# A change to a kernel

A Trainium2 kernel in raw Bass. Each change is traced through the code before it is run; then its result is given, and at the end why.

## The inputs

From the reference program:

~~~python
D_MODEL = 1024
BATCH = 1
SEQ = 512
DEPTH = 2
N_MIXERS = 2
N_POOL_LAYERS = (DEPTH + 1) // 2
N_SGU_LAYERS = DEPTH // 2
POOL_WINDOWS = (2, 4, 8, 16)
POOL_GROUPS = 4
POOL_WIDTH = D_MODEL
POOL_GROUP_DIM = POOL_WIDTH // POOL_GROUPS
SGU_CHUNK = 128
SGU_HEADS = 4
SGU_WIDTH = 2 * D_MODEL
SGU_HEAD_DIM = SGU_WIDTH // SGU_HEADS
N_EXPERTS = 64
TOP_K = 8
N_GROUPS = 8
TOPK_GROUPS = 4
EXPERT_DIM = D_MODEL // 4
SHARED_DIM = EXPERT_DIM
ROUTED_SCALE = 2.5
EXPERT_BLOCK = 128
DEEPNORM_ALPHA = (2 * DEPTH) ** 0.25
DEEPNORM_BETA = (8 * DEPTH) ** -0.25
LN_EPS = 1e-5
kernel_name = "hybrid_pool_sgu_moe_deepnorm"
_drawn_inputs = setup_inputs
def setup_inputs(seed: int = 0) -> dict:
    key = jax.random.key(seed)
    keys = iter(jax.random.split(key, 32))
    def nrm(shape, scale):
        return jax.random.normal(next(keys), shape, jnp.float32) * scale
    beta = DEEPNORM_BETA
    return {
        "x": nrm((BATCH, SEQ, D_MODEL), 1.0),
        "pool_w_in": nrm((N_POOL_LAYERS, D_MODEL, POOL_WIDTH), D_MODEL ** -0.5),
        "pool_w_grp": nrm((N_POOL_LAYERS, POOL_GROUPS, POOL_GROUP_DIM, POOL_GROUP_DIM), POOL_GROUP_DIM ** -0.5),
        "pool_scale": 1.0 + nrm((N_POOL_LAYERS, POOL_WIDTH), 0.1),
        "pool_w_out": nrm((N_POOL_LAYERS, POOL_WIDTH, D_MODEL), beta * POOL_WIDTH ** -0.5),
        "sgu_w_in": nrm((N_SGU_LAYERS, D_MODEL, 2 * SGU_WIDTH), D_MODEL ** -0.5),
        "sgu_b_in": nrm((N_SGU_LAYERS, 2 * SGU_WIDTH), 0.02),
        "sgu_ln_g": 1.0 + nrm((N_SGU_LAYERS, SGU_WIDTH), 0.1),
        "sgu_ln_b": nrm((N_SGU_LAYERS, SGU_WIDTH), 0.02),
        "sgu_w_s": nrm((N_SGU_LAYERS, SGU_HEADS, SGU_CHUNK, SGU_CHUNK), SGU_CHUNK ** -0.5),
        "sgu_b_s": 1.0 + nrm((N_SGU_LAYERS, SGU_HEADS, SGU_CHUNK), 0.1),
        "sgu_w_out": nrm((N_SGU_LAYERS, SGU_WIDTH, D_MODEL), beta * SGU_WIDTH ** -0.5),
        "ln_mix_g": 1.0 + nrm((DEPTH, D_MODEL), 0.1),
        "ln_mix_b": nrm((DEPTH, D_MODEL), 0.02),
        "moe_w_router": nrm((DEPTH, D_MODEL, N_EXPERTS), D_MODEL ** -0.5),
        "moe_router_bias": nrm((DEPTH, N_EXPERTS), 0.01),
        "moe_w_gate": nrm((DEPTH, N_EXPERTS, D_MODEL, EXPERT_DIM), D_MODEL ** -0.5),
        "moe_w_up": nrm((DEPTH, N_EXPERTS, D_MODEL, EXPERT_DIM), D_MODEL ** -0.5),
        "moe_w_down": nrm((DEPTH, N_EXPERTS, EXPERT_DIM, D_MODEL), beta * EXPERT_DIM ** -0.5),
        "moe_sh_gate": nrm((DEPTH, D_MODEL, SHARED_DIM), D_MODEL ** -0.5),
        "moe_sh_up": nrm((DEPTH, D_MODEL, SHARED_DIM), D_MODEL ** -0.5),
        "moe_sh_down": nrm((DEPTH, SHARED_DIM, D_MODEL), beta * SHARED_DIM ** -0.5),
        "ln_ffn_g": 1.0 + nrm((DEPTH, D_MODEL), 0.1),
        "ln_ffn_b": nrm((DEPTH, D_MODEL), 0.02),
    }
def setup_inputs(seed=0):
    import zlib
    import numpy as np
    out = dict(_drawn_inputs(seed))
    spreads = {}
    factors = {'sgu_b_in': 3.479, 'sgu_ln_b': 4.292}
    for name, (base, spread) in spreads.items():
        noise = np.random.default_rng([zlib.crc32(name.encode()), seed]).standard_normal(out[name].shape)
        drawn = base * np.exp(spread * noise) if base else spread * noise
        out[name] = __import__('jax').numpy.asarray(drawn.astype(out[name].dtype))
    for name, factor in factors.items():
        out[name] = (out[name] * factor).astype(out[name].dtype)
    return out
~~~

## The kernel

This version passes the check below. Parts that the changes do not touch are left out, as marked.

~~~python
from contextlib import ExitStack
import concourse.bass as bass
from concourse import mybir
ALU = mybir.AluOpType
# ... lines 5 to 10 stand in the diff
BANK = 512
CAP = 112
RING = 12
AHEAD = 5
ROWS = 4
WAYS = 4
# ... lines 17 to 26 left out
def hybrid_trunk(nc, x, pool_w_in, pool_w_grp, pool_scale, pool_w_out, sgu_w_in, sgu_b_in, sgu_ln_g, sgu_ln_b,
                 sgu_w_s, sgu_b_s, sgu_w_out, ln_mix_g, ln_mix_b, moe_w_router, moe_router_bias, moe_w_gate,
                 moe_w_up, moe_w_down, moe_sh_gate, moe_sh_up, moe_sh_down, ln_ffn_g, ln_ffn_b, out):
    _, S, D = x.shape
    DEPTH, E, _, F = moe_w_gate.shape
    T = S // P
    K = D // P
    J = F // P
# ... lines 35 to 38 left out
    SW = sgu_w_in.shape[2] // 2
    KS = SW // P
    HEADS = sgu_w_s.shape[1]
    ALPHA = (2 * DEPTH) ** 0.25
    HALF = D // 2
# ... lines 44 to 53 stand in the diff
        def sb(name, shape, dt=F32):
            return ctx.enter_context(nc.sbuf_tensor(name, shape, dt))
# ... lines 56 to 63 stand in the diff
        ones = sb("ones", [P, P])
# ... lines 65 to 69 left out
        scale_col = sb("scale_col", [P, K])
# ... lines 71 to 75 left out
        mv = sb("mv", [P, T, 2])
        std = sb("std", [P, T])
        rstd = sb("rstd", [P, T])
# ... lines 79 to 84 stand in the diff
            for d in dims:
                n *= d
            assert at + n <= WORK
            v = work[:, at:at + n]
            if len(dims) == 2:
                v = v.rearrange("p (a b) -> p a b", a=dims[0])
            if len(dims) == 3:
                v = v.rearrange("p (a b c) -> p a b c", a=dims[0], b=dims[1])
            return v, at + n
        gain_shift, end = area(0, 2, D)
        ZP = 16 + S
        z_pad, at = area(end, 2, ZP)
# ... lines 97 to 103 stand in the diff
        v_bias, at = area(at, 2, 256)
        wsT, at = area(at, HEADS, P)
        ws_sum, at = area(at, HEADS, P)
        bs_row, at = area(at, HEADS, P)
        ws_raw, _ = area(T * SW, HEADS, P)
        xg, at = area(end, WAYS, D)
        xgT, at = area(at, 2, K, CAP)
        sil, at = area(at, 2, J * CAP)
        hT, at = area(at, 2, J, CAP)
        y_at = at
        y_sb, at = area(at, WAYS, D)
        onehot, at = area(at, 2, T, CAP)
        slot_no, at = area(at, CAP)
        table, at = area(at, T, E * 3)
        posm, at = area(at, T, E)
        sh_sil, at = area(at, J, S)
        sh_hT, at = area(at, J, S)
        slots, at = area(at, E * 3)
# ... lines 122 to 139 left out
        gsum, r_at = area(r_at, T)
# ... lines 141 to 146 stand in the diff
        small = sem("small")
        rows_used = sem("rows_used")
        x_in = sem("x_in")
        gain_in = sem("gain_in")
        dve_step = sem("dve_step")
# ... lines 152 to 158 stand in the diff
        u_ps, u_sb, sp_ps, gated_ok = map(sem, ("u_ps", "u_sb", "sp_ps", "gated_ok"))
        names = ("mix_ps mix_res "
                 "x1_stored table_ok shg_ps sh_sil_ok sh_h_ok shy_ps base_ok "
                 "o_w o_onehot o_idx_ps o_idx o_gath o_gathered o_t o_xgt_a o_xgt_b o_h o_silu o_hok o_y o_ya o_yb o_scat o_scattered o_done").split()
        L = [{n: sem(f"{n}_{l}") for n in names} for l in range(DEPTH)]
        onehot_ok, idx_ps, idx_ok, t_ps, xgt_a, xgt_b, h_ps, silu_ok, h_ok, y_ps, ya, yb = map(
            sem, ("onehot_ok", "idx_ps", "idx_ok", "t_ps", "xgt_a", "xgt_b", "h_ps", "silu_ok", "h_ok", "y_ps", "ya", "yb"))
        gathered = [sem(f"gathered{i}") for i in range(WAYS)]
        scattered = [sem(f"scattered{i}") for i in range(WAYS)]
        rows_in = [sem(f"rows_in{i}") for i in range(ROWS)]
        logit_ps, score_ok, chosen_ok, pos_ps, slots_ok, zeroed = map(
# ... lines 170 to 180 stand in the diff
            return count(i, r, WAYS, 16) + 16 + l * 16 * (E // WAYS)
        def wait_scattered(eng, l):
            for b in range(WAYS):
                eng.wait_ge(scattered[b], 16 * (E // WAYS) * (l + 1))
        def gate_up_view(place):
            return ring[:, place, :].rearrange("p (c f) -> p c f", c=K)
        def down_view(place):
            return ring[:, place, :].rearrange("p (j d) -> p j d", j=J)
# ... lines 189 to 196 stand in the diff
                        yield "w", pool_w_in[0][:, u * 256:(u + 1) * 256].rearrange("(p c) f -> p c f", c=K)
                    yield "w", pool_w_grp[0].rearrange("g (k p) d -> p (g k) d", p=P)
                    for u in range(4):
                        yield "r", pool_w_out[0][u * 256:(u + 1) * 256, :].rearrange("(k p) d -> p k d", p=P)
                else:
                    for u in list(range(8, 16)) + list(range(8)):
# ... lines 203 to 230 stand in the diff
                sp.dma_start(ring[:, place, :], src).then_inc(landed[place], 16)
            def load_gate_up(l, i, r):
                wait(sp, h_ps, nth(l, i, r) - WAYS + 1)
                load(l, i, r, 0, moe_w_gate)
                load(l, i, r, 1, moe_w_up)
            def load_down(l, i, r):
                wait(sp, y_ps, nth(l, i, r) - WAYS + 1)
                load(l, i, r, 2, moe_w_down)
            def load_rows(l):
                wait_scattered(sp, l)
                sp.wait_ge(L[l]["o_done"], 1)
                picks = picked_dram[l].rearrange("(t p k) d -> t p (k d)", t=T, k=TOP)
                for n in range(T * TOP // 2):
                    g = l * T * TOP // 2 + n
                    wait(sp, rows_used, (g - ROWS + 1 if n >= ROWS else 0))
# ... lines 246 to 268 stand in the diff
                    i = body * WAYS
# ... lines 270 to 300 left out
        def _(pool):
# ... lines 302 to 348 left out
            for l in range(DEPTH):
# ... lines 350 to 352 left out
                else:
# ... lines 354 to 357 left out
                    for u in range(8):
# ... lines 359 to 362 left out
                        if u == 1:
                            pool.wait_ge(ws_in, 32)
                            gp.affine_select(out=ws_raw, in_=ws_raw, compare_op=ALU.is_ge, fill=0.0, base=0,
                                             pattern=[[0, HEADS], [-1, P]], channel_multiplier=1).then_inc(ws_cut, 1)
                    pool.wait_ge(sp_ps, KS)
                    load_gain_shift(ln_mix_g[l], ln_mix_b[l])
                for t in range(T):
                    pool.wait_ge(norm_done, 2 * l * T + t + 1)
                    pool.dma_start(x1_dram[l][t * P:(t + 1) * P, :], x_tok[:, t, :]).then_inc(s["x1_stored"], 16)
# ... lines 372 to 426 left out
        def _(act):
            sc = nc.scalar
            chain = [0]
            def link(ins):
                chain[0] += 1
                ins.then_inc(act_step, 1)
                act.wait_ge(act_step, chain[0])
            with nc.allow_non_contiguous_dma(reason="per-channel columns, a few hundred numbers"):
                act.dma_start(scale_col[:, :], pool_scale[0].rearrange("(k p) -> p k", p=P)).then_inc(small, 16)
                act.dma_start(sgu_cols[:, 0, :], sgu_b_in[0, 0:SW].rearrange("(k p) -> p k", p=P)).then_inc(small, 16)
# ... lines 437 to 442 left out
            SMALL_ALL = 16 * (5 + DEPTH)
# ... lines 444 to 451 stand in the diff
                    if q == 0 and t == 0:
                        act.wait_ge(consts, 11)
                    sc.activation(std[:, t:t + 1], mv[:, t, 1:2], ACT.Sqrt, bias=eps[:, 0:1]).then_inc(norm_std, 1)
            def silu(l, i, r):
                g = nth(l, i, r)
                act.wait_ge(h_ps, g + 1)
# ... lines 458 to 465 left out
            def y_half(l, i, r):
                g, b = nth(l, i, r), r % WAYS
                act.wait_ge(y_ps, g + 1)
# ... lines 469 to 471 left out
                sc.activation(y_sb[0:CAP, b, 0:HALF], ps[2][0:CAP, :], ACT.Copy,
# ... lines 473 to 480 stand in the diff
                            act.wait_ge(small, SMALL_ALL)
# ... lines 482 to 496 stand in the diff
                    act.wait_ge(wsum_ps, 1)
                    sc.activation(ws_sum[:, :, :], ps[7][:, :].rearrange("p (h n) -> p h n", h=HEADS), ACT.Copy).then_inc(wsum_ok, 1)
                    for u in range(8):
                        for t in range(T):
# ... lines 501 to 506 stand in the diff
                                act.wait_ge(v_var, t + 1)
                                sc.activation(std[:, t:t + 1], mv[:, t, 1:2], ACT.Sqrt, bias=eps[:, 0:1]).then_inc(v_std, 1)
                        act.wait_ge(u_ps, j + 1)
                        if j == 0:
# ... lines 511 to 516 stand in the diff
                sc.activation(scores.rearrange("p t e -> p (t e)"), ps[6][:, 0:T * E], ACT.Sigmoid).then_inc(score_ok, 1)
                act.wait_ge(s["shg_ps"], 1)
                for j in range(J):
                    sc.activation(sh_sil[:, j, :], ps[j][:, :], ACT.Silu).then_inc(s["sh_sil_ok"], 1)
# ... lines 521 to 539 left out
                with act.If(n_most > CAP):
                    with act.Fori(0, E) as e:
                        n_e = act.value_load(counts_i[0:1, bass.ds(e, 1)], min_val=0, max_val=S)
                        with act.If(n_e > CAP):
                            for p in range(PASSES - 1):
# ... lines 545 to 552 left out
                                sc.activation(y_sb[0:CAP, 0, 0:HALF], ps[2][0:CAP, :], ACT.Copy,
                                              scale=slots[0:CAP, bass.ds(e * 3 + 2, 1)]).then_inc(s["o_ya"], 1)
# ... lines 555 to 559 left out
                            act.sem_inc(s["o_ya"], PASSES - 1)
# ... lines 561 to 566 stand in the diff
            ve = nc.vector
            chain = [0]
            def link(ins):
                chain[0] += 1
                ins.then_inc(dve_step, 1)
# ... lines 572 to 580 stand in the diff
                ve.bn_aggr(mv[:, t, :], stats[:, t, 0:2, :].rearrange("p a b -> p (a b)")).then_inc(norm_var, 1)
            def norm_apply(q, t):
# ... lines 583 to 593 stand in the diff
                ve.tensor_tensor(onehot[:, r % 2, :, :], slot_no.unsqueeze(1).to_broadcast([P, T, CAP]),
# ... lines 595 to 670 left out
            def place_tokens(l):
                s = L[l]
                dve.wait_ge(pos_ps, l + 1)
                flat = posm.rearrange("p t e -> p (t e)")
# ... lines 675 to 682 left out
            for g, w in enumerate(WINDOWS):
                m = ve.tensor_scalar(edge[:, g, :], edge[:, g, :], 1.0 / w, float(w), ALU.max, ALU.mult)
# ... lines 685 to 692 stand in the diff
                        z = z_pad[:, j % 2, :]
# ... lines 694 to 698 left out
                        link(ve.tensor_tensor(a[:, 16:32], a[:, 16:32], edge[:, g, :], ALU.mult))
                        m = ve.scalar_tensor_tensor(out=pooled[:, j, :], in0=a[:, 16:], scalar=1.0 / WINDOWS[g],
# ... lines 701 to 706 stand in the diff
                        for t in range(T):
# ... lines 708 to 743 stand in the diff
                    norm_stats(2 * l, t)
# ... lines 745 to 790 left out
                with dve.If(n_most > CAP):
                    wait_scattered(dve, l)
                    dve.wait_ge(ya, E * (l + 1))
                    with dve.Fori(0, E) as e:
# ... lines 795 to 824 left out
                            dve.sem_inc(s["o_yb"], PASSES - 1)
# ... lines 826 to 831 stand in the diff
                        n = t * (TOP // 2) + k
# ... lines 833 to 841 left out
        def _(pe):
            te = nc.tensor
            def turn(q):
                for t in range(T):
                    if q > 0:
                        pe.wait_ge(norm_done, (q - 1) * T + t + 1)
                    if t >= 2:
# ... lines 849 to 863 stand in the diff
                wait(pe, idx_ok, g)
# ... lines 865 to 892 left out
            def down(l, i, r):
# ... lines 894 to 904 left out
                m.then_inc(y_ps, 1)
            pe.wait_ge(consts, 11)
            for l in range(DEPTH):
                s = L[l]
                if l == 0:
# ... lines 910 to 918 stand in the diff
                            if 2 * g + jd >= 2:
                                pe.wait_ge(grp_sb, 2 * g + jd - 1)
                            for k in range(2):
                                m = te.matmul(ps[4 + jd][:, :], w[:, g, k, jd * P:(jd + 1) * P], pooled[:, 2 * g + k, :],
                                              start=(k == 0), stop=(k == 1))
# ... lines 924 to 943 stand in the diff
                    for h in range(HEADS):
                        m = te.transpose(ps[6][:, h * P:(h + 1) * P], ws_raw[:, h, :], ident[:, :])
                    m.then_inc(ws_ps, 1)
                    pe.wait_ge(ws_ok, 1)
# ... lines 948 to 960 stand in the diff
# ... lines 961 to 963 left out
                        if j >= 2:
                            pe.wait_ge(gated_ok, j - 1)
                        for t in range(T):
# ... lines 967 to 998 stand in the diff
                    pe.wait_ge(small, 16 * (5 + DEPTH))
                for t in range(T):
                    for c in range(K):
                        m = te.matmul(ps[6][:, t * E:(t + 1) * E], xT[:, c, t * P:(t + 1) * P], wr[:, l, c, :],
                                      start=(c == 0), stop=(c == K - 1))
# ... lines 1004 to 1010 stand in the diff
                                          start=(c == 0), stop=(c == K - 1))
                    m.then_inc(s["shg_ps"], 1)
                pe.wait_ge(score_ok, l + 1)
                pe.wait_ge(chosen_ok, l + 1)
                for t in range(T):
                    for b in range(t + 1):
                        te.matmul(ps[6][:, t * E:(t + 1) * E], before[:, :] if b == t else ones[:, :], chosen[:, b, :],
                                  start=(b == 0), stop=(b == t))
# ... lines 1019 to 1025 stand in the diff
                        n = 2 * t + h
# ... lines 1027 to 1031 left out
                        m.then_inc(s["shy_ps"], 1)
# ... lines 1033 to 1105 left out
def kernel(**inputs):
# ... lines 1107 to 1112 left out
    for name in _INS:
        a = _np.ascontiguousarray(inputs[name])
        arrays[f"in_{name}_dram"] = a
        args.append(nc.dram_tensor(f"in_{name}_dram", a.shape, _mybir.dt.from_np(a.dtype), kind="ExternalInput").ap())
    args.append(nc.dram_tensor("out_0_dram", tuple(inputs["x"].shape), _mybir.dt.float32, kind="ExternalOutput").ap())
# ... lines 1118 to 1120 left out
~~~

## The check

Each version is built for the chip and then run in the instruction-level simulator with its race detector on. The run must end, and the outputs must be finite and agree with the reference within bounds. A version can fail by a data race, a semaphore race, a deadlock, NaN or inf, wrong values, a read of memory that it has not written, or a refusal by the build. The simulator fills memory that was never written with NaN and refuses most reads of bytes that still belong to an earlier tile.

## Change 1, to the kernel above

~~~diff
--- before.py
+++ after.py
@@ -5,6 +5,7 @@
 ACT = mybir.ActivationFunctionType
 AX = mybir.AxisListType
 F32 = mybir.dt.float32
+F32R = mybir.dt.float32r
 U32 = mybir.dt.uint32
 I32 = mybir.dt.int32
 P = 128
@@ -44,10 +45,23 @@
     PASSES = -(-S // CAP)
     assert D == 1024 and S == 512 and F == 256 and E == 64 and SW == 2048 and RING == 3 * WAYS
     UNIT = 2 * D
+    LAG = 4
     LAST_BODY = (E - AHEAD) // WAYS
-    MIX_UNITS = (4 + 1 + 4 + 3, 8 + 8 + 8 + 3)
-    MIX_BASE = (0, MIX_UNITS[0] + 3 * E)
-    MOE_BASE = (MIX_UNITS[0], MIX_BASE[1] + MIX_UNITS[1])
+    RAW = (3, 4, 5, 0, 1, 2)
+    RAW_UNITS = (4 + 1 + 4, 8 + 8 + 8)
+    GROUP_UNIT = 4
+    OUT_UNITS = (4, 8)
+    SPLITS = (8, 24)
+    raw_at, moe_base, loaded = {}, [], [0] * RING
+    for l in range(DEPTH):
+        for m in range(RAW_UNITS[l]):
+            loaded[RAW[m % len(RAW)]] += 1
+            raw_at[l, m] = RAW[m % len(RAW)], 16 * loaded[RAW[m % len(RAW)]]
+        moe_base.append(list(loaded))
+        for u in range(3 * (E + 1)):
+            loaded[u % RING] += 1
+    split_units = [(l, m) for l in range(DEPTH) for m in range(RAW_UNITS[l]) if (l, m) != (0, GROUP_UNIT)]
+    split_no = {unit: n for n, unit in enumerate(split_units)}
     x1_dram = [nc.dram_tensor(f"mixed_rows_{l}", [S, D], F32, kind="Internal").ap() for l in range(DEPTH)]
     picked_dram = [nc.dram_tensor(f"picked_rows_{l}", [S * TOP, D], F32, kind="Internal").ap() for l in range(DEPTH)]
     with ExitStack() as ctx:
@@ -56,8 +70,14 @@
         def sem(name):
             return ctx.enter_context(nc.semaphore(name))
         ps = [ctx.enter_context(nc.psum_tensor(f"ps{i}", [P, BANK], F32)) for i in range(8)]
+        def alias(name, at, shape):
+            return nc.alloc_sbuf_tensor_at(name, shape, F32R, offset=at)
+        def next_place():
+            return -(-nc.sbuf_base // 32) * 32
+        ring_at = next_place()
         ring = sb("ring", [P, RING, UNIT])
         x_tok = sb("x_tok", [P, T, D])
+        xT_at = next_place()
         xT = sb("xT", [P, K, S])
         ident = sb("ident", [P, P])
         before = sb("before", [P, P])
@@ -79,6 +99,7 @@
         counts_i = sb("counts_i", [P, E], I32)
         most_i = sb("most_i", [P, 1], I32)
         WORK = 18432
+        work_at = next_place()
         work = sb("work", [P, WORK])
         def area(at, *dims):
             n = 1
@@ -97,7 +118,7 @@
         win_a, at = area(at, ZP)
         win_b, at = area(at, ZP)
         pooled, at = area(at, K, S)
-        pool_yT, at = area(at, K, S)
+        yT_at, at = at, at + 2 * K * S
         edge, at = area(at, len(WINDOWS), 16)
         v_tok, at = area(0, T, SW)
         gT, at = area(at, KS, S)
@@ -141,6 +162,14 @@
         grec, r_at = area(r_at, T)
         most, r_at = area(r_at, 1)
         assert r_at <= end_rows
+        xT_high = alias("xT_high", xT_at, [P, K, S])
+        xT_low = alias("xT_low", ring_at + 4 * UNIT * 6, [P, K, S])
+        w_high = [alias(f"w_high{i}", ring_at + 4 * UNIT * (8 + 2 * i), [P, UNIT]) for i in range(2)]
+        w_low = [alias(f"w_low{i}", ring_at + 4 * UNIT * (9 + 2 * i), [P, UNIT]) for i in range(2)]
+        yT_high = alias("yT_high", work_at + 4 * yT_at, [P, K, S])
+        yT_low = alias("yT_low", work_at + 4 * (yT_at + K * S), [P, K, S])
+        gT_high = alias("gT_high", work_at + 4 * T * SW, [P, KS, S])
+        gT_low = alias("gT_low", work_at, [P, T, SW])
         landed = [sem(f"landed{i}") for i in range(RING)]
         consts = sem("consts")
         const_step = sem("const_step")
@@ -152,7 +181,9 @@
         act_step = sem("act_step")
         out_stored = sem("out_stored")
         carrier = sem("carrier")
-        z_ps, z_sb, pooled_ok, grp_ps, grp_sb = map(sem, ("z_ps", "z_sb", "pooled_ok", "grp_ps", "grp_sb"))
+        high_ok, low_ok = sem("high_ok"), sem("low_ok")
+        out_used = sem("out_used")
+        z_ps, z_sb, pooled_ok, grp_ps, grp_hi, grp_sb = map(sem, ("z_ps", "z_sb", "pooled_ok", "grp_ps", "grp_hi", "grp_sb"))
         bias_in = [sem("bias_in0"), sem("bias_in1")]
         v_ps, v_add, v_sb, v_var, v_std, v_ok = map(sem, ("v_ps", "v_add", "v_sb", "v_var", "v_std", "v_ok"))
         ws_in, ws_cut, ws_ps, ws_ok, wsum_ps, wsum_ok = map(sem, ("ws_in", "ws_cut", "ws_ps", "ws_ok", "wsum_ps", "wsum_ok"))
@@ -170,11 +201,23 @@
             sem, ("logit_ps", "score_ok", "chosen_ok", "pos_ps", "slots_ok", "zeroed"))
         norm_var, norm_std, norm_done = map(sem, ("norm_var", "norm_std", "norm_done"))
         x_turned, xT_a, xT_b = map(sem, ("x_turned", "xT_a", "xT_b"))
-        def landed_count(n):
-            return 16 * (n // RING + 1)
         def expert_unit(l, i, r, k):
-            n = MOE_BASE[l] + 3 * r + k
-            return n % RING, i * 4 + landed_count(n)
+            u = 3 * (r + 1) + k
+            place = u % RING
+            return place, i * 4 + 16 * (moe_base[l][place] + u // RING + 1)
+        def wait_split_used(eng, n):
+            l, m = split_units[n]
+            q = m - (RAW_UNITS[l] - OUT_UNITS[l])
+            if q >= OUT_UNITS[l] - 2:
+                eng.wait_ge(L[l]["mix_ps"], 2 * T)
+            elif q >= 0:
+                eng.wait_ge(out_used, l * (OUT_UNITS[0] - 2) + q + 1)
+            elif l == 0:
+                eng.wait_ge(z_ps, 2 * m + 2)
+            elif m < 8:
+                eng.wait_ge(v_ps, T * (m + 1))
+            else:
+                eng.wait_ge(u_ps, 2 * (m - 8) + 2)
         def nth(l, i, r):
             return count(i, r) + l * E
         def uses(l, i, r):
@@ -189,8 +232,6 @@
         block = ctx.enter_context(nc.Block())
         @block.sync
         def _(sp):
-            for t in range(T):
-                sp.dma_start(x_tok[:, t, :], x[0, t * P:(t + 1) * P, :]).then_inc(x_in, 16)
             def mixer_sources(l):
                 if l == 0:
                     for u in range(4):
@@ -203,28 +244,13 @@
                         yield "w", sgu_w_in[0][:, u * 256:(u + 1) * 256].rearrange("(p c) f -> p c f", c=K)
                     for u in range(8):
                         yield "r", sgu_w_out[0][u * 256:(u + 1) * 256, :].rearrange("(k p) d -> p k d", p=P)
-                yield "w", moe_sh_gate[l].rearrange("(p c) f -> p c f", c=K)
-                yield "w", moe_sh_up[l].rearrange("(p c) f -> p c f", c=K)
-                yield "r", moe_sh_down[l].rearrange("(p j) d -> p j d", j=J)
-            def wait_mixer_unit(l, m):
-                s, u = L[l], m
-                if l == 0:
-                    if u < 4:
-                        return sp.wait_ge(z_ps, 2 * u + 2)
-                    if u < 5:
-                        return sp.wait_ge(grp_ps, K)
+            def wait_raw_used(l, m):
+                if (l, m) == (0, GROUP_UNIT):
+                    sp.wait_ge(grp_ps, K)
                 else:
-                    if u < 8:
-                        return sp.wait_ge(v_ps, T * (u + 1))
-                    if u < 16:
-                        return sp.wait_ge(u_ps, 2 * (u - 8) + 2)
-                u -= MIX_UNITS[l] - 3
-                if u < 0:
-                    sp.wait_ge(s["mix_ps"], 2 * T)
-                elif u < 2:
-                    sp.wait_ge(s["shg_ps"], u + 1)
-                else:
-                    sp.wait_ge(s["shy_ps"], 2 * T)
+                    sp.wait_ge(low_ok, split_no[l, m] + 1)
+            def last_raw(l, place):
+                return max(m for m in range(RAW_UNITS[l]) if raw_at[l, m][0] == place)
             def load(l, i, r, k, w):
                 place, _ = expert_unit(l, 0, r, k)
                 src = w[l, bass.ds(count(i, r), 1)].rearrange("o (p c) f -> p (o c f)", p=P)
@@ -246,23 +272,37 @@
                     half = n % (TOP // 2)
                     sp.dma_start(rows[n % ROWS], picks[n // (TOP // 2), :, half * 2 * D:(half + 1) * 2 * D]
                                  ).then_inc(rows_in[n % ROWS], 16)
-            EARLY = 6
+            EARLY = 3
             for l in range(DEPTH):
                 s = L[l]
                 for m, (kind, src) in enumerate(mixer_sources(l)):
-                    n = MIX_BASE[l] + m
                     if l > 0 and m == EARLY:
                         load_rows(l - 1)
-                    if m >= RING:
-                        wait_mixer_unit(l, m - RING)
+                    place = raw_at[l, m][0]
+                    if m >= len(RAW):
+                        wait_raw_used(l, m - len(RAW))
                     elif l > 0:
-                        sp.wait_ge(y_ps if m % 3 == 2 else h_ps, l * E - WAYS + m // 3 + 1)
-                    place = n % RING
+                        sp.wait_ge(y_ps if place % 3 == 2 else h_ps, l * E - (WAYS - 1 if place >= 3 else 0))
                     dst = ring[:, place, :].rearrange("p (c f) -> p c f", c=K if kind == "w" else 2)
                     sp.dma_start(dst, src).then_inc(landed[place], 16)
+                    if l == 0 and m == 0:
+                        for t in range(T):
+                            sp.dma_start(x_tok[:, t, :], x[0, t * P:(t + 1) * P, :]).then_inc(x_in, 16)
+                for k, w in enumerate((moe_sh_gate, moe_sh_up, moe_sh_down)):
+                    wait_raw_used(l, last_raw(l, k))
+                    sp.dma_start(ring[:, k, :].rearrange("p (c f) -> p c f", c=w.shape[1] // P),
+                                 w[l].rearrange("(p c) f -> p c f", p=P)).then_inc(landed[k], 16)
                 for r in range(WAYS):
                     for k, w in enumerate((moe_w_gate, moe_w_up, moe_w_down)):
-                        wait_mixer_unit(l, MIX_UNITS[l] - RING + 3 * r + k)
+                        place = expert_unit(l, 0, r, k)[0]
+                        if r == 0:
+                            wait_raw_used(l, last_raw(l, place))
+                        elif place < 3:
+                            sp.wait_ge(s["shy_ps"] if k == 2 else s["shg_ps"], 2 * T if k == 2 else k + 1)
+                        elif place < 8:
+                            sp.wait_ge(z_ps if l == 0 else u_ps, K if l == 0 else KS)
+                        else:
+                            sp.wait_ge(s["mix_ps"], 2 * T)
                         load(l, 0, r, k, w)
                 load_gate_up(l, 0, WAYS)
                 with sp.Fori(1, E // WAYS - 1) as body:
@@ -444,8 +484,17 @@
             def turn(q):
                 for t in range(T):
                     act.wait_ge(x_turned, q * T + t + 1)
-                    sc.activation(xT[:, 0:4, t * P:(t + 1) * P],
-                                  ps[4 + 2 * (t % 2)][:, :].rearrange("p (c n) -> p c n", c=4), ACT.Copy).then_inc(xT_a, 1)
+                    for half in range(2 if q % 2 == 0 else 1):
+                        dst = xT_high if q % 2 == 0 else xT
+                        m = sc.activation(dst[:, 4 * half:4 * half + 4, t * P:(t + 1) * P],
+                                          ps[2 * (t % 2) + half][:, :].rearrange("p (c n) -> p c n", c=4), ACT.Copy)
+                    m.then_inc(xT_a, 1)
+            def split_high(n):
+                place, there = raw_at[split_units[n]]
+                act.wait_ge(landed[place], there)
+                if n >= 2:
+                    wait_split_used(act, n - 2)
+                sc.activation(w_high[n % 2][:, :], ring[:, place, :], ACT.Copy).then_inc(high_ok, 1)
             def norm(q):
                 for t in range(T):
                     act.wait_ge(norm_var, q * T + t + 1)
@@ -473,8 +522,15 @@
                               scale=slots[0:CAP, bass.ds(count(i, r) * 3 + 2, 1)]).then_inc(ya, 1)
             for l in range(DEPTH):
                 s = L[l]
+                if l == 0:
+                    split_high(0)
                 turn(2 * l)
                 if l == 0:
+                    split_high(1)
+                    def y_high(jd):
+                        act.wait_ge(grp_ps, jd + 1)
+                        sc.activation(yT_high[:, jd, :], ps[4 + jd % 2][:, :], ACT.Copy,
+                                      scale=scale_col[:, jd:jd + 1]).then_inc(grp_hi, 1)
                     for j in range(K):
                         act.wait_ge(z_ps, j + 1)
                         if j == 0:
@@ -482,15 +538,15 @@
                         if j >= 2:
                             act.wait_ge(pooled_ok, j - 1)
                         sc.activation(z_pad[:, j % 2, 16:], ps[j % 4][:, :], ACT.Copy).then_inc(z_sb, 1)
-                        if j % 2 == 1 and j >= 3:
-                            for jd in (j - 3, j - 2):
-                                act.wait_ge(grp_ps, jd + 1)
-                                sc.activation(pool_yT[:, jd, :], ps[4 + jd % 2][:, :], ACT.Copy,
-                                              scale=scale_col[:, jd:jd + 1]).then_inc(grp_sb, 1)
-                    for jd in (K - 2, K - 1):
-                        act.wait_ge(grp_ps, jd + 1)
-                        sc.activation(pool_yT[:, jd, :], ps[4 + jd % 2][:, :], ACT.Copy,
-                                      scale=scale_col[:, jd:jd + 1]).then_inc(grp_sb, 1)
+                        if j % 2 == 1:
+                            split_high(j // 2 + 2)
+                            if j >= 3:
+                                y_high(j - 3)
+                                y_high(j - 2)
+                    y_high(K - 2)
+                    y_high(K - 1)
+                    split_high(6)
+                    split_high(7)
                 else:
                     act.wait_ge(ws_ps, 1)
                     sc.activation(wsT[:, :, :], ps[6][:, :].rearrange("p (h n) -> p h n", h=HEADS), ACT.Copy).then_inc(ws_ok, 1)
@@ -501,6 +557,7 @@
                             act.wait_ge(v_add, u * T + t + 1)
                             blk = v_tok[:, t, u * 256:(u + 1) * 256]
                             sc.activation(blk, blk, ACT.Gelu_apprx_tanh).then_inc(v_sb, 1)
+                        split_high(SPLITS[0] + u + 2)
                     for j in range(KS):
                         if j == 1:
                             for t in range(T):
@@ -511,6 +568,10 @@
                             act.wait_ge(ws_ps, 1)
                         sc.activation(gT[:, j, :], ps[4 + j % 2][:, :], ACT.Gelu_apprx_tanh,
                                       bias=sgu_cols[:, 0, j:j + 1]).then_inc(u_sb, 1)
+                        if j % 2 == 1:
+                            split_high(SPLITS[0] + 8 + j // 2 + 2)
+                    for q in range(2, OUT_UNITS[1]):
+                        split_high(SPLITS[0] + 16 + q)
                 norm(2 * l)
                 turn(2 * l + 1)
                 act.wait_ge(logit_ps, l + 1)
@@ -561,6 +622,9 @@
                         act.nop()
                 with act.Else():
                     act.nop()
+                if l + 1 < DEPTH:
+                    split_high(SPLITS[0])
+                    split_high(SPLITS[0] + 1)
                 norm(2 * l + 1)
         @block.vector
         def _(dve):
@@ -572,9 +636,22 @@
                 dve.wait_ge(dve_step, chain[0])
             def turn(q):
                 for t in range(T):
+                    banks = [ps[2 * (t % 2) + half][:, :].rearrange("p (c n) -> p c n", c=4) for half in range(2)]
                     dve.wait_ge(x_turned, q * T + t + 1)
-                    ve.tensor_copy(xT[:, 4:8, t * P:(t + 1) * P],
-                                   ps[5 + 2 * (t % 2)][:, :].rearrange("p (c n) -> p c n", c=4)).then_inc(xT_b, 1)
+                    if q % 2:
+                        ve.tensor_copy(xT[:, 4:8, t * P:(t + 1) * P], banks[1]).then_inc(xT_b, 1)
+                        continue
+                    dve.wait_ge(xT_a, q * T + t + 1)
+                    for half in range(2):
+                        at = (slice(None), slice(4 * half, 4 * half + 4), slice(t * P, (t + 1) * P))
+                        m = ve.tensor_tensor(xT_low[at], banks[half], xT_high[at].bitcast(F32), ALU.subtract)
+                    m.then_inc(xT_b, 1)
+            def split_low(n):
+                place, there = raw_at[split_units[n]]
+                dve.wait_ge(landed[place], there)
+                dve.wait_ge(high_ok, n + 1)
+                ve.tensor_tensor(w_low[n % 2][:, :], ring[:, place, :], w_high[n % 2][:, :].bitcast(F32),
+                                 ALU.subtract).then_inc(low_ok, 1)
             def norm_stats(q, t):
                 for h in range(2):
                     link(ve.bn_stats(stats[:, t, h, :], x_tok[:, t, h * HALF:(h + 1) * HALF]))
@@ -583,11 +660,12 @@
                 dve.wait_ge(norm_std, q * T + t + 1)
                 link(ve.reciprocal(rstd[:, t:t + 1], std[:, t:t + 1]))
                 xt = x_tok[:, t, :]
-                link(ve.tensor_scalar(xt, xt, mv[:, t, 0:1], rstd[:, t:t + 1], ALU.subtract, ALU.mult))
                 if t == 0:
                     dve.wait_ge(gain_in, 32 * (q + 1))
-                link(ve.tensor_tensor(xt, xt, gain_shift[:, 0, :], ALU.mult))
-                ve.tensor_tensor(xt, xt, gain_shift[:, 1, :], ALU.add).then_inc(norm_done, 1)
+                link(ve.scalar_tensor_tensor(out=xt, in0=xt, scalar=mv[:, t, 0:1], in1=gain_shift[:, 0, :],
+                                             op0=ALU.subtract, op1=ALU.mult))
+                ve.scalar_tensor_tensor(out=xt, in0=xt, scalar=rstd[:, t:t + 1], in1=gain_shift[:, 1, :],
+                                        op0=ALU.mult, op1=ALU.add).then_inc(norm_done, 1)
             def onehot_of(l, i, r):
                 g = nth(l, i, r)
                 wait(dve, idx_ps, g - 1)
@@ -685,8 +763,16 @@
             link(m)
             for l in range(DEPTH):
                 s = L[l]
+                if l == 0:
+                    split_low(0)
                 turn(2 * l)
                 if l == 0:
+                    split_low(1)
+                    def y_low(jd):
+                        dve.wait_ge(grp_hi, jd + 1)
+                        ve.scalar_tensor_tensor(out=yT_low[:, jd, :], in0=ps[4 + jd % 2][:, :],
+                                                scalar=scale_col[:, jd:jd + 1], in1=yT_high[:, jd, :].bitcast(F32),
+                                                op0=ALU.mult, op1=ALU.subtract).then_inc(grp_sb, 1)
                     for j in range(K):
                         g = j // 2
                         dve.wait_ge(z_sb, j + 1)
@@ -701,6 +787,15 @@
                                                     in1=z[:, 16:], op0=ALU.mult, op1=ALU.subtract)
                         m.then_inc(pooled_ok, 1)
                         dve.wait_ge(pooled_ok, j + 1)
+                        if j % 2 == 1:
+                            split_low(j // 2 + 2)
+                            if j >= 3:
+                                y_low(j - 3)
+                                y_low(j - 2)
+                    y_low(K - 2)
+                    y_low(K - 1)
+                    split_low(6)
+                    split_low(7)
                 else:
                     for u in range(8):
                         dve.wait_ge(bias_in[u % 2], 16 * (u // 2 + 1))
@@ -708,36 +803,50 @@
                             dve.wait_ge(v_ps, u * T + t + 1)
                             ve.tensor_tensor(v_tok[:, t, u * 256:(u + 1) * 256], ps[t][:, 0:256], v_bias[:, u % 2, :],
                                              ALU.add).then_inc(v_add, 1)
+                        split_low(SPLITS[0] + u + 2)
                     for t in range(T):
                         dve.wait_ge(v_sb, 7 * T + t + 1)
                         for h in range(4):
                             link(ve.bn_stats(stats[:, t, h, :], v_tok[:, t, h * 512:(h + 1) * 512]))
                         ve.bn_aggr(mv[:, t, :], stats[:, t, :, :].rearrange("p a b -> p (a b)")).then_inc(v_var, 1)
+                    split_low(SPLITS[0] + 10)
                     for t in range(T):
                         dve.wait_ge(v_std, t + 1)
                         link(ve.reciprocal(rstd[:, t:t + 1], std[:, t:t + 1]))
                         ve.tensor_scalar(v_tok[:, t, :], v_tok[:, t, :], mv[:, t, 0:1], rstd[:, t:t + 1],
                                          ALU.subtract, ALU.mult).then_inc(v_ok, 1)
+                    split_low(SPLITS[0] + 11)
                     dve.wait_ge(wsum_ok, 1)
-                    for j in range(KS):
+                    def gate(j):
                         h = j * HEADS // KS
                         tail = v_bias[:, j % 2, 0:P]
                         link(ve.scalar_tensor_tensor(out=tail, in0=ws_sum[:, h, :], scalar=sgu_cols[:, 2, j:j + 1],
                                                      in1=bs_row[:, h, :], op0=ALU.mult, op1=ALU.add))
                         dve.wait_ge(sp_ps, j + 1)
-                        bank = ps[6 + j % 2][:, :].rearrange("p (t n) -> p t n", t=T)
+                        flat = ps[6 + j % 2][:, :]
+                        bank = flat.rearrange("p (t n) -> p t n", t=T)
                         link(ve.scalar_tensor_tensor(out=bank, in0=bank, scalar=sgu_cols[:, 1, j:j + 1],
                                                      in1=tail.unsqueeze(1).to_broadcast([P, T, P]),
                                                      op0=ALU.mult, op1=ALU.add))
                         dve.wait_ge(u_sb, j + 1)
-                        m = ve.tensor_tensor(gT[:, j, :], gT[:, j, :], ps[6 + j % 2][:, :], ALU.mult)
-                        m.then_inc(gated_ok, 1)
-                        dve.wait_ge(gated_ok, j + 1)
+                        link(ve.tensor_tensor(flat, gT[:, j, :], flat, ALU.mult))
+                        link(ve.tensor_copy(gT_high[:, j, :], flat))
+                        ve.tensor_tensor(gT_low[:, :, j * P:(j + 1) * P], bank,
+                                         gT_high[:, j, :].bitcast(F32).rearrange("p (t n) -> p t n", t=T),
+                                         ALU.subtract).then_inc(gated_ok, 1)
+                    for w in range(2, 8):
+                        gate(2 * w - LAG)
+                        gate(2 * w - LAG + 1)
+                        split_low(SPLITS[0] + 8 + w + 2)
+                    for j in range(KS - LAG, KS):
+                        gate(j)
+                    for q in range(2, OUT_UNITS[1]):
+                        split_low(SPLITS[0] + 16 + q)
                 for t in range(T):
                     for h in range(2):
                         dve.wait_ge(s["mix_ps"], 2 * t + h + 1)
                         xt = x_tok[:, t, h * HALF:(h + 1) * HALF]
-                        m = ve.scalar_tensor_tensor(out=xt, in0=xt, scalar=ALPHA, in1=ps[2 * (t % 2) + h][:, :],
+                        m = ve.scalar_tensor_tensor(out=xt, in0=xt, scalar=ALPHA, in1=ps[2 * t + h][:, :],
                                                     op0=ALU.mult, op1=ALU.add)
                         m.then_inc(s["mix_res"], 1)
                     dve.wait_ge(s["mix_res"], 2 * t + 2)
@@ -826,6 +935,9 @@
                         dve.nop()
                 with dve.Else():
                     dve.nop()
+                if l + 1 < DEPTH:
+                    split_low(SPLITS[0])
+                    split_low(SPLITS[0] + 1)
                 dve.wait_ge(s["base_ok"], 2 * T)
                 for t in range(T):
                     for k in range(TOP // 2):
@@ -849,15 +961,27 @@
                         pe.wait_ge(xT_a, q * T + t - 1)
                         pe.wait_ge(xT_b, q * T + t - 1)
                     for c in range(K):
-                        m = te.transpose(ps[4 + 2 * (t % 2) + c // 4][:, (c % 4) * P:(c % 4 + 1) * P],
+                        m = te.transpose(ps[2 * (t % 2) + c // 4][:, (c % 4) * P:(c % 4 + 1) * P],
                                          x_tok[:, t, bass.ds(c, P, step=K)], ident[:, :])
                     m.then_inc(x_turned, 1)
                 pe.wait_ge(xT_a, q * T + T)
                 pe.wait_ge(xT_b, q * T + T)
-            def mixer_unit(l, m):
-                n = MIX_BASE[l] + m
-                pe.wait_ge(landed[n % RING], landed_count(n))
-                return n % RING
+            def split_unit(l, m):
+                n = split_no[l, m]
+                pe.wait_ge(low_ok, n + 1)
+                return w_high[n % 2], w_low[n % 2]
+            def product3(out, left, right, first, last):
+                te.matmul(out, left[0], right[0], start=first, stop=False)
+                te.matmul(out, left[0], right[1], start=False, stop=False)
+                return te.matmul(out, left[1], right[0], start=False, stop=last)
+            def by_column(halves, at):
+                return [w[:, :].rearrange("p (c f) -> p c f", c=K)[:, at[0], at[1]] for w in halves]
+            def x_part(c, tokens):
+                return xT_high[:, c, tokens], xT_low[:, c, tokens]
+            def shared_unit(l, k):
+                place, there = expert_unit(l, 0, -1, k)
+                pe.wait_ge(landed[place], there)
+                return place
             def token_list(l, i, r):
                 g = nth(l, i, r)
                 pe.wait_ge(onehot_ok, g + 1)
@@ -910,9 +1034,9 @@
                     pe.wait_ge(x_in, 16 * T)
                     turn(0)
                     def group_product(g):
-                        place = MIX_BASE[0] + 4
+                        place, there = raw_at[0, GROUP_UNIT]
                         if g == 0:
-                            mixer_unit(0, 4)
+                            pe.wait_ge(landed[place], there)
                         w = ring[:, place, :].rearrange("p (g k d) -> p g k d", g=4, k=2)
                         pe.wait_ge(pooled_ok, 2 * g + 2)
                         for jd in range(2):
@@ -924,20 +1048,18 @@
                             m.then_inc(grp_ps, 1)
                     for j in range(K):
                         if j % 2 == 0:
-                            place = mixer_unit(0, j // 2)
+                            w = split_unit(0, j // 2)
                         if j >= 4:
                             pe.wait_ge(z_sb, j - 3)
-                        w = gate_up_view(place)
                         for c in range(K):
-                            m = te.matmul(ps[j % 4][:, :], w[:, c, (j % 2) * P:(j % 2 + 1) * P], xT[:, c, :],
-                                          start=(c == 0), stop=(c == K - 1))
+                            m = product3(ps[j % 4][:, :], by_column(w, (c, slice((j % 2) * P, (j % 2 + 1) * P))),
+                                         x_part(c, slice(0, S)), c == 0, c == K - 1)
                         m.then_inc(z_ps, 1)
                         if j % 2 == 1 and j >= 3:
                             group_product((j - 3) // 2)
                     group_product(3)
                     pe.wait_ge(z_sb, K)
                     pe.wait_ge(grp_sb, K)
-                    mid, n_out, first = pool_yT, 4, 5
                 else:
                     turn(2)
                     pe.wait_ge(ws_cut, 1)
@@ -948,13 +1070,13 @@
                     te.matmul(ps[7][:, :], ones[:, :], wsT[:, :, :].rearrange("p h n -> p (h n)"),
                               start=True, stop=True).then_inc(wsum_ps, 1)
                     for u in range(8):
-                        w = gate_up_view(mixer_unit(1, u))
+                        w = split_unit(1, u)
                         for t in range(T):
                             if u >= 1:
                                 pe.wait_ge(v_add, (u - 1) * T + t + 1)
                             for c in range(K):
-                                m = te.matmul(ps[t][:, 0:256], xT[:, c, t * P:(t + 1) * P], w[:, c, :],
-                                              start=(c == 0), stop=(c == K - 1))
+                                m = product3(ps[t][:, 0:256], x_part(c, slice(t * P, (t + 1) * P)),
+                                             by_column(w, (c, slice(0, 256))), c == 0, c == K - 1)
                             m.then_inc(v_ps, 1)
                     def spatial(j):
                         h = j * HEADS // KS
@@ -967,32 +1089,43 @@
                             m = te.matmul(ps[6 + j % 2][:, t * P:(t + 1) * P], v_tok[:, t, j * P:(j + 1) * P],
                                           wsT[:, h, :], start=True, stop=True)
                         m.then_inc(sp_ps, 1)
-                    LAG = 4
                     for j in range(KS):
                         if j % 2 == 0:
-                            w = gate_up_view(mixer_unit(1, 8 + j // 2))
+                            w = split_unit(1, 8 + j // 2)
                         if j >= 2:
                             pe.wait_ge(u_sb, j - 1)
                         for c in range(K):
-                            m = te.matmul(ps[4 + j % 2][:, :], w[:, c, (j % 2) * P:(j % 2 + 1) * P], xT[:, c, :],
-                                          start=(c == 0), stop=(c == K - 1))
+                            m = product3(ps[4 + j % 2][:, :], by_column(w, (c, slice((j % 2) * P, (j % 2 + 1) * P))),
+                                         x_part(c, slice(0, S)), c == 0, c == K - 1)
                         m.then_inc(u_ps, 1)
                         if j >= LAG:
                             spatial(j - LAG)
                     for j in range(KS - LAG, KS):
                         spatial(j)
                     pe.wait_ge(gated_ok, KS)
-                    mid, n_out, first = gT, 8, 16
-                places = [mixer_unit(l, first + u) for u in range(n_out)]
+                def mixed(k, t):
+                    if l == 0:
+                        return yT_high[:, k, t * P:(t + 1) * P], yT_low[:, k, t * P:(t + 1) * P]
+                    return gT_high[:, k, t * P:(t + 1) * P], gT_low[:, t, k * P:(k + 1) * P]
+                def out_product(q, w, t, h):
+                    for kk in range(2):
+                        k = 2 * q + kk
+                        cols = slice(kk * D + h * HALF, kk * D + (h + 1) * HALF)
+                        m = product3(ps[2 * t + h][:, :], mixed(k, t), (w[0][:, cols], w[1][:, cols]),
+                                     k == 0, k == 2 * OUT_UNITS[l] - 1)
+                    return m
+                first = RAW_UNITS[l] - OUT_UNITS[l]
+                for q in range(OUT_UNITS[l] - 2):
+                    w = split_unit(l, first + q)
+                    for t in range(T):
+                        for h in range(2):
+                            m = out_product(q, w, t, h)
+                    m.then_inc(out_used, 1)
+                last_two = [(q, split_unit(l, first + q)) for q in range(OUT_UNITS[l] - 2, OUT_UNITS[l])]
                 for t in range(T):
                     for h in range(2):
-                        n = 2 * t + h
-                        if n >= 4:
-                            pe.wait_ge(s["mix_res"], n - 3)
-                        for k in range(2 * n_out):
-                            w = down_view(places[k // 2])
-                            m = te.matmul(ps[2 * (t % 2) + h][:, :], mid[:, k, t * P:(t + 1) * P],
-                                          w[:, k % 2, h * HALF:(h + 1) * HALF], start=(k == 0), stop=(k == 2 * n_out - 1))
+                        for q, w in last_two:
+                            m = out_product(q, w, t, h)
                         m.then_inc(s["mix_ps"], 1)
                 turn(2 * l + 1)
                 if l == 0:
@@ -1004,7 +1137,7 @@
                 m.then_inc(logit_ps, 1)
                 pe.wait_ge(s["mix_res"], 2 * T)
                 for k in range(2):
-                    w = gate_up_view(mixer_unit(l, first + n_out + k))
+                    w = gate_up_view(shared_unit(l, k))
                     for j in range(J):
                         for c in range(K):
                             m = te.matmul(ps[2 * k + j][:, :], w[:, c, bass.ds(j, P, step=J)], xT[:, c, :],
@@ -1019,7 +1152,7 @@
                 for b in range(T):
                     m = te.matmul(ps[6][:, T * E:(T + 1) * E], ones[:, :], chosen[:, b, :], start=(b == 0), stop=(b == T - 1))
                 m.then_inc(pos_ps, 1)
-                w = down_view(mixer_unit(l, first + n_out + 2))
+                w = down_view(shared_unit(l, 2))
                 pe.wait_ge(s["sh_h_ok"], J)
                 for t in range(T):
                     for h in range(2):
~~~

### Trace

1. Hunks in order.
- Constants: `F32R`; placement tables `RAW`, `raw_at`, `moe_base`, `split_no`; `LAG` moves up.
- SBUF: `alias` places F32R tensors. `xT_high` sits on `xT`, `xT_low` on ring places 6-7, `w_high`/`w_low` on places 8-11, `yT_high`/`yT_low` in `work`, `gT_high` on `gT`, and `gT_low` at `work_at`.
- Semaphores: `high_ok`, `low_ok`, `out_used`, `grp_hi`; helpers `expert_unit`, `wait_split_used`.
- SP: raw units use places 0-5; shared weights use places 0-2; the first expert loads get new waits.
- ACT: `turn` on banks 0-3, `split_high`, `y_high`.
- DVE: `turn`, `split_low`, a fused norm, `y_low`, a new `gate`, and a residual from bank `2 * t + h`.
- PE: `product3`, and output products over eight banks with the `mix_res` waits removed.

2. Space. The layer-0 areas are 2048 (gain) + 1056 (`z_pad`) + 528 + 528 + 4096 (`pooled`) + 8192 (`yT`) + 64 (`edge`) = 16512 words, below 18432. Layer 1: 8192 + 8192 + 512 + 3 * 512 = 18432, exactly `WORK`. `xT_low` needs 8 * 512 = 4096 words, two ring places of 2048. These sizes close.

3. Can the layer-0 split deadlock? Units 0-3 are splits 0-3; the output units 5-8 are splits 4-7. ACT runs `split_high(2)` after j=1 and waits `z_ps >= 2`, which PE reaches from unit 0 alone. After j=5 split 4 waits `z_ps >= 6`, from units 0-2. Split 6 waits `out_used >= 1`; PE reaches that after `grp_sb >= 8`, and `y_low(6)` and `y_low(7)` precede `split_low(6)`. SP reuses place 3 for m=6 after `low_ok >= 1`. The last unit m=8 goes to place 5 after m=2 is split. No cycle.

4. Are the first expert loads safe? With r=0, k=0, `u = 3`, place 3: the load waits `last_raw`. Place 6 is r=1, guarded by `z_ps >= 8`, after which `xT_low` is dead. Place 8 and above wait `mix_ps >= 8`, after the last reads of `w_high`/`w_low`. For r=3, u=12 maps to place 0 and waits `shg_ps >= 1`. The landed target adds `u // RING`, giving the second increment there, counted from `moe_base`. Closed.

5. Layer 1 preparation. `split_high(8)` needs place 3, which SP loads before `EARLY = 3` stops it at `load_rows`; split 9 needs place 4, also loaded. DVE runs both splits before consuming rows, so `load_rows` is not needed first. ACT waits `mix_ps` of layer 0 through split 6. Closed on the printed waits.

6. Layer 1 splitting. `split_high(8 + u + 2)` waits `v_ps >= 4(u + 1)`, supplied by unit u. After j=1 split 18 waits `u_ps >= 2`. DVE takes split 18 after issuing `v_var`, which ACT needs at j=1; split 19 follows the `v_ok` writes. PE j=4 needs split 18, and `spatial(0)` needs `v_ok`. At w=2 DVE gates 0 and 1, needing `sp_ps >= 2`, reached at PE j=5, before split 20. No cycle appears.

7. PSUM. The output writes banks 0-7. For l=1 they follow `gated_ok >= 16`, and that increment is on the last read of bank 7; gate 15 also needed `u_sb`. The next `turn` writes banks 0-1 at t=0 after `norm_done` for t=0, whose residual read those banks; at t=1 it writes banks 2-3 likewise. The removed `mix_res` waits therefore are not missed. Each DVE instruction in `gate` has one PSUM tensor input, and writes fp32 to PSUM, which the Trainium skill (PSUM) allows.

8. `gT_low` lifetime against `v_tok`. Gate j writes `gT_low[:, :, j * P:(j + 1) * P]` after `sp_ps >= j + 1`. Spatial j read exactly those token columns of `v_tok`, and later spatial products read other columns. The reuse of `v_tok` is sound.

9. Who else owns word 0 of `work`? `gain_shift, end = area(0, 2, D)` owns words 0 to 2047. `gT_low` is `[P, T, SW]` at `work_at`, so its t=0 row is words 0 to 2047 too, the very same bytes. In layer 1 the Pool queue still holds the untouched lines `pool.wait_ge(sp_ps, KS)` and `load_gain_shift(ln_mix_g[l], ln_mix_b[l])`. `sp_ps >= 16` used to mean that `v_tok` was dead. Now those bytes carry live data beyond that point.

10. Is there another order? With `sp_ps` at 16, DVE still has at least gate 15 to run: its `gT_low` write covers words 1920-2047 for t=0, and gate 15 itself waits `sp_ps >= 16`. PE then waits `gated_ok >= 16` and reads `gT_low[:, 0, k * P:(k + 1) * P]` for k = 0 to 15 in `out_product`, t=0. The gain DMA is released at `sp_ps = 16`, with neither `gated_ok` nor `mix_ps` on the printed line. On the other side, `gain_in` is awaited only in `norm_apply`, after the residual. Nothing printed orders the DMA write with gate 15's DVE write or PE's reads. The body of `load_gain_shift` is left out, but it is unchanged, and the passing code needed no wait there on `gated_ok` or on layer 1's `mix_ps`.

11. Effect. The Trainium skill (architecture overview) says engines synchronise only through semaphores, and calls unsynchronised access to the same memory a hazard. If the DMA lands first or midway, the low parts of t=0 are replaced by gains near 1, so values would be wrong as well; if DVE writes last, the gains themselves are spoiled. With the detector on, the unordered overlap is reported first.

12. Remaining places. `norm_apply` computes (x - mean) * g, then * rstd + b, which is algebraically the same; each step is linked. Layer 0's `yT_low` lies at words 12352-16447, clear of the gain area, so the fault concerns layer 1 only.

13. Forecast: the ring reuse, split handshakes and eight-bank output close. The decisive fault is the layer-1 gain load into words 0-2047 of `work` after `sp_ps >= KS`, overlapping live `gT_low`. It does not depend on schedule for being unordered, so a data race is expected; wrong values would be the consequence behind it.

Verdict before the run: it fails with a data race (chance of passing: 5 in 100).

### Result

The version failed with a data race.

~~~text
RaceCondition: Single-core race (core 0)
WRITE(gT_low_58) without proper synchronization with prior op WRITE(work) that updates gain_in to 96, but this WRITE only waited on gain_in >= 64. The prior op is SDMA packets on SWDGE queue 0 (qPoolDynamic) engines 0,1,2,3,4,5,6,7,8,9,10,11,12,13,14,15 (#147 on engine 0).
Prior Instruction I-881 :  PL DMACopy out=[dt.float32@work_set+1024:[[18432, 128], [1, 1024]]] in=[dt.float32@in_ln_mix_b_dram_set+1024:[[0, 128], [1, 1024]]] queue=qPoolDynamic mode=Copy oob_is_err=True cce_op=AluOpType.bypass single_packet=False ant_dge_precooked=False  update:S[gain_in]+=16
Current Instruction I-3529 : DVE TensorTensor wait:S[dve_step]>=188 out=[dt.float32r@gT_low_58_set+1792:[[8192, 128], [2048, 4], [1, 128]]] in=[dt.float32@ps6_set:[[512, 128], [1, 512]], dt.float32@gT_high_57_set+7168:[[8192, 128], [1, 512]]] op=AluOpType.subtract  update:S[gated_ok]++1
~~~

## Trying a fix

Steps 9 and 10 found this fault. I-881 loads `ln_mix_b[1]` into `work` words 1024-2047, raising `gain_in` to 96. I-3529 is gate 14: its t=0 `gT_low` write covers words 1792-1919. DVE had awaited only 64, for layer 0's second norm.

~~~diff
--- before.py
+++ after.py
@@ -405,5 +405,5 @@
                             gp.affine_select(out=ws_raw, in_=ws_raw, compare_op=ALU.is_ge, fill=0.0, base=0,
                                              pattern=[[0, HEADS], [-1, P]], channel_multiplier=1).then_inc(ws_cut, 1)
-                    pool.wait_ge(sp_ps, KS)
+                    pool.wait_ge(L[l]["mix_ps"], 2 * T)
                     load_gain_shift(ln_mix_g[l], ln_mix_b[l])
                 for t in range(T):
~~~

`mix_ps >= 8` in layer 1 follows PE's wait for all 16 `gated_ok` and its last read of `gT_low`, so both DVE writes and PE reads precede the gain DMA. PE needs no gain before that count, and DVE needs `gain_in >= 96` only in `norm_apply`, after the residual, so no cycle arises. The remaining risk is a fault in the ring or alias handshakes, or in numerics, that the early stop hid. Chance of passing: 80 in 100.

The patched version passed the check.

The run passed, so the gain load no longer overlaps the `gT_low` accesses; the patched version was not run on a chip. The patch cures the fault but adds more order than needed: `mix_ps` at 2 already follows the last t=0 read, and the other rows begin at word 2048. Waiting for 8 also holds the gain load behind the products of the last two output units for t=1 to t=3.

## Why change 1 failed

The Trainium skill (architecture overview) says that engines synchronise only through semaphores, so a DMA over bytes that other engines use must wait for their last write and read. Before the change `sp_ps >= KS` was enough, because only `v_tok` lived there and the spatial products were its last readers. A chip could be harmed too, since the bytes hold live data.

The trace in hindsight. The forecast of a data race was right, and steps 9 and 10 decided it. Step 10 takes gate 15 as the certain case; the message names gate 14. That gate is unordered too, because spatial product 15 waits for `gated_ok` at 14 only, which gates 0 to 13 supply.

Three steps hold a false detail, and none changes the verdict. Step 7 says "Each DVE instruction in `gate` has one PSUM tensor input, and writes fp32 to PSUM": the first, into `tail`, has no PSUM input, and only the two that write `bank` and `flat` write PSUM. Step 11 says that the low parts of t=0 "are replaced by gains near 1": that fits words 0 to 1023, while words 1024 to 2047 take the shifts of `ln_mix_b`, drawn at a scale of 0.02. The words of gates 14 and 15 lie among the shifts. Step 12 says of `norm_apply` that "each step is linked": the last instruction is not passed to `link`, but raises `norm_done`, as it did before the change.

The body of `load_gain_shift` was left out; the message confirms its write of the shifts.

To carry over. When a change gives new live data to a region that a DMA or another engine overwrites later, check that the overwrite is ordered after the last write and read of the new data, not only after the last use of the old.
